# A change to a kernel

A Trainium2 kernel in raw Bass. Each change is traced through the code before it is run; then its result is given, and at the end why.

## The inputs

From the reference program:

~~~python
D_MODEL = 1024
BATCH = 1
SEQ = 256
DEPTH = 2
N_MIXERS = 2
N_ATTN_LAYERS = (DEPTH + 1) // 2
N_HGRN_LAYERS = DEPTH // 2
ATT_HEADS = 16
ATT_HEAD_DIM = 64
ATT_KV_HEADS = 2
Q_LORA_RANK = 256
IDX_HEADS = 8
IDX_DIM = 128
INDEX_TOPK = 256
Q_BLOCK = 128
ATT_KV_DIM = ATT_KV_HEADS * ATT_HEAD_DIM
ATT_IN_DIM = Q_LORA_RANK + 2 * ATT_KV_DIM + IDX_DIM + IDX_HEADS
HGRN_EXPAND = 128
HGRN_HEADS = D_MODEL // HGRN_EXPAND
HGRN_F_DIM = HGRN_HEADS * HGRN_EXPAND
HGRN_V_DIM = D_MODEL // HGRN_HEADS
HGRN_CHUNK = 64
HGRN_IN_DIM = 2 * HGRN_F_DIM + D_MODEL + D_MODEL
D_FF = -(-8 * D_MODEL // (3 * 256)) * 256
ROPE_THETA = 500000.0
ATT_ROT_DIM = ATT_HEAD_DIM // 4
IDX_ROT_DIM = IDX_DIM // 4
DEEPNORM_ALPHA = (2 * DEPTH) ** 0.25
DEEPNORM_BETA = (8 * DEPTH) ** -0.25
LN_EPS = 1e-5
RMS_EPS = 1e-6
DEPTH_2 = 1
CHUNK = 64
GLA_HEADS = 4
GLA_DK = 128
GLA_DV = 256
GLA_LOWRANK = 16
GLA_GATE_TEMP = 16.0
MLA_HEADS = 8
MLA_Q_LORA = 384
MLA_KV_LORA = 256
MLA_NOPE = 128
def setup_inputs(seed=0):
    out = dict(first_inputs(seed))
    for name, value in second_inputs(seed + 1).items():
        if name != "x":
            out[name + "_2"] = value
    return out
def setup_inputs(seed=0):
    import zlib
    import numpy as np
    out = dict(_drawn_inputs(seed))
    spreads = {}
    factors = {'att_g_cq': 7.5,
     'att_g_ik': 7.673,
     'att_b_ik': 8.0,
     'hgrn_g_norm': 7.647,
     'gla_norm_2': 27.536,
     'q_norm_2': 8.0,
     'kv_norm_2': 8.0,
     'b_gate_2': 8.0,
     'post_mix_norm_2': 3.307,
     'pre_ffn_norm_2': 3.423,
     'post_ffn_norm_2': 17.106,
     'b_a2_2': 3.976}
    for name, (base, spread) in spreads.items():
        noise = np.random.default_rng([zlib.crc32(name.encode()), seed]).standard_normal(out[name].shape)
        drawn = base * np.exp(spread * noise) if base else spread * noise
        out[name] = __import__('jax').numpy.asarray(drawn.astype(out[name].dtype))
    for name, factor in factors.items():
        out[name] = (out[name] * factor).astype(out[name].dtype)
    return out
~~~

## The kernel

This version passes the check below. Parts that the changes do not touch are left out, as marked.

~~~python
import math
import numpy as np
import concourse.bass as bass
from concourse import mybir
from contextlib import ExitStack
F32 = mybir.dt.float32
F32R = mybir.dt.float32r
BF16 = mybir.dt.bfloat16
I32 = mybir.dt.int32
ALU = mybir.AluOpType
ACT = mybir.ActivationFunctionType
AX = mybir.AxisListType
T = 256
D = 1024
P = 128
KD = D // P
# ... lines 17 to 27 left out
CH = 64
NCH = T // CH
LEVELS = [128, 64, 32, 16, 8, 4, 2, 1]
MASKED = [0] + LEVELS[2:]
# ... lines 32 to 34 left out
HX = [("f", 0), ("q", 0), ("g", 0), ("q", 1), ("f", 1), ("q", 2), ("g", 1), ("f", 2), ("q", 3), ("g", 2), ("f", 3), ("g", 3)]
# ... lines 36 to 41 left out
        self.sem, self.n, self.read = sem, 0, {}
    def up(self, k=1):
        self.n += k
        return k
    def now(self):
        return self.n
    def due(self, engine, k=1):
        self.read[id(engine)] = self.read.get(id(engine), 0) + k
        return self.read[id(engine)]
# ... lines 51 to 132 left out
def build(nc, A, out, marks):
    ctx = ExitStack()
    with ctx:
# ... lines 136 to 143 left out
        x_res = sb("x_res", [P, 2, D])
        xh = sb("xh", [P, KD, T], F32R)
        xl = sb("xl", [P, KD, T], F32R)
# ... lines 147 to 149 left out
        gt, inv24, inv_t = cst[:, 0:46], cst[:, 302:326], cst[:, 326:327]
# ... lines 151 to 208 left out
        masked_a = cut(15360, 2, len(MASKED) * CH)
        at_h = cut(16256, 2, 3, P)
        o_sq = cut(17024, 4, P)
        evens = [cut(15104, T), cut(17536, P)]
        lb, one_lb, lb_x = small[:, 84:92], small[:, 92:100], small[:, 100:124]
# ... lines 214 to 228 left out
        ps = ctx.enter_context(nc.psum_tensor("ps", [P, 8, 512], F32))
# ... lines 230 to 234 left out
        act_step, dve_step, pool_step = Signal(sem("act_step")), Signal(sem("dve_step")), Signal(sem("pool_step"))
        def signals(names):
            return [Signal(sem(n)) for n in names.split()]
        consts, reduced, xt_ps, xt_done, xh_done, x_ready, nh_done, nx_ready = signals(
# ... lines 239 to 256 left out
        lb_in, lb_exp, hg_v, f_sig, x_sig, x_done, squared, hg_rs, normed = signals(
            "lb_in lb_exp hg_v f_sig x_sig x_done squared hg_rs normed")
        based, grown, carried, levels_ps, cross_ready, masked_ready, at_ready, av_ps = signals(
# ... lines 260 to 264 left out
        FIRST = dict(marks)
        t_wo, t_ffn0, t_hi, t_hx, t_hwo, t_ffn1 = (FIRST[k] for k in ("wo", "ffn0", "hi", "hx", "hwo", "ffn1"))
# ... lines 267 to 294 left out
        V = nc.vector
        mm = nc.tensor.matmul
# ... lines 297 to 334 left out
        def rows_t(pe, n, t, bank, k_hi, k_lo, start, stop, src=None, halves=(0, 1)):
            low_ready(pe, n)
            s, x = ring(n), slice(t * P, (t + 1) * P)
            high, low = src or (xh, xl)
            for c in halves:
                for k in range(2):
                    o = k * D + c * 512
                    last = mm3(ps[:, bank + c, :], (high[:, k_hi + k, x], low[:, k_lo + k, x]),
                               (wh[:, s, o:o + 512], wl[:, s, o:o + 512]), start and k == 0, stop and k == 1, skip=True)
            return last
# ... lines 345 to 384 left out
        def step(dve, ins):
            ins.then_inc(dve_step.sem, dve_step.up())
            dve.wait_ge(dve_step.sem, dve_step.now())
# ... lines 388 to 468 left out
        def two(x, c):
            return x[:, 2 * c:2 * c + 2, :]
        def bank2(b):
            return ps[:, b, :].rearrange("p (k t) -> p k t", k=2)
# ... lines 473 to 496 left out
        def rope_ps(dve, done, x, cos, sin, half, to, m_ps, m_sb, scale=None):
# ... lines 498 to 654 left out
        def attend_act(act, pairs, scale, outputs):
            def exps(i):
                act.wait_ge(nmx_ready.sem, nmx_ready.due(act))
                for e in range(2):
                    for t, (c0, c1) in enumerate(((0, P), (P, 3 * P))):
                        at = 8 + 8 * (i % 2) + 2 * e + t
                        x = lg[i % 3][:, e, c0:c1]
                        ins = nc.scalar.activation(x, x, ACT.Exp, bias=small[:, at + 4:at + 5], scale=scale,
# ... lines 663 to 677 left out
        def attend_dve(dve, pairs, scale, bias, outputs):
# ... lines 679 to 695 left out
            def normalised(i):
# ... lines 697 to 700 left out
                for e in range(2):
                    for t, (c0, c1) in enumerate(((0, P), (P, 3 * P))):
                        x = lg[i % 3][:, e, c0:c1]
                        w = at + 4 + 2 * e + t
                        ins = V.tensor_scalar(x, x, small[:, w:w + 1], None, ALU.mult)
# ... lines 706 to 720 left out
        def dsa_act(act):
# ... lines 722 to 764 left out
            for c, b in enumerate((1, 3, 6, 7)):
                act.wait_ge(ix_ps.sem, ix_ps.due(act))
                nc.scalar.activation(two(relus[1], c), bank2(b), ACT.Relu).then_inc(relu_done.sem, relu_done.up())
            hi_until(act, 7)
            act.wait_ge(used, 4)
            nc.scalar.activation(kr, bank2(2), ACT.Copy).then_inc(kr_done.sem, kr_done.up())
            act.wait_ge(q_ps.sem, q_ps.due(act))
            for c in range(2):
                last = nc.scalar.activation(q[:, 0, c * 512:(c + 1) * 512], ps[:, 1 + 2 * c, :], ACT.Copy,
                                            scale=small[:, 4:5])
# ... lines 775 to 790 left out
            for c in range(4):
                act.wait_ge(qt_ps.sem, qt_ps.due(act))
                nc.scalar.activation(two(qt, c), bank2(4 + c), ACT.Copy).then_inc(qt_done.sem, qt_done.up())
# ... lines 794 to 798 left out
        def dsa_dve(dve):
# ... lines 800 to 880 left out
            mask = ps[:, 3, 0:3 * P]
# ... lines 882 to 887 left out
            def outputs(i):
                V.tensor_tensor(xl[:, i, :], ps[:, 6 + i % 2, 0:T], xh[:, i, :].bitcast(F32), ALU.subtract
                ).then_inc(x_ready.sem, x_ready.up())
            attend_dve(dve, HEADS // 2, HD ** -0.5, sbias[:], outputs)
        def dsa_pool(pool):
# ... lines 893 to 904 left out
            gp.tensor_tensor(up, m[2], m[3], ALU.add).then_inc(k_rot.sem, k_rot.up())
# ... lines 906 to 916 left out
        def flip_pe(pe, t, bank, src):
            for b in range(2):
                pe.wait_ge(xn_ready.sem, xn_ready.due(pe))
                for k in range(4):
                    c = (4 * b + k) * P
                    last = nc.tensor.transpose(ps[:, bank + b, k * P:(k + 1) * P], src[:, t, c:c + P], ident[:])
                last.then_inc(xt_ps.sem, xt_ps.up())
        def flip_act(act, t, bank):
            for b in range(2):
                act.wait_ge(xt_ps.sem, xt_ps.due(act))
                nc.scalar.activation(xh[:, 4 * b:4 * b + 4, t * P:(t + 1) * P], bank4(bank + b), ACT.Copy
                ).then_inc(xh_done.sem, xh_done.up())
        def flip_dve(dve, t, bank):
            for b in range(2):
                dve.wait_ge(xh_done.sem, xh_done.due(dve))
                to, of = (w[:, 4 * b:4 * b + 4, t * P:(t + 1) * P] for w in (xl, xh))
                V.tensor_tensor(to, bank4(bank + b), of.bitcast(F32), ALU.subtract
                ).then_inc(x_ready.sem, x_ready.up())
# ... lines 935 to 947 left out
        def root_act(act, t, which):
            act.wait_ge(var_ready.sem, var_ready.due(act))
            nc.scalar.activation(log_of(t), var_of(t), ACT.Ln, bias=eps[:, which:which + 1]
            ).then_inc(act_step.sem, act_step.up())
            act.wait_ge(act_step.sem, act_step.now())
            nc.scalar.activation(root_of(t), log_of(t), ACT.Exp, scale=-0.5).then_inc(rs_ready.sem, rs_ready.up())
        def layer_norm_dve(dve, t, bank, g, b_, gains, done):
# ... lines 955 to 966 left out
            for b in range(2):
                c = slice(b * 512, (b + 1) * 512)
                V.scalar_tensor_tensor(out=x_res[:, t, c], in0=ps[:, bank + b, :], scalar=root_of(t),
                                       in1=gain[b_][:, c], op0=ALU.mult, op1=ALU.add).then_inc(done.sem, done.up())
        def rms_add_dve(dve, t, bank, g, gains, done):
# ... lines 972 to 974 left out
            V.scalar_tensor_tensor(out=var_of(t), in0=mean_of(t), scalar=mean_of(t), in1=var_of(t),
                                   op0=ALU.mult, op1=ALU.add).then_inc(var_ready.sem, var_ready.up())
# ... lines 977 to 981 left out
            for b in range(2):
                x = x_res[:, t, b * 512:(b + 1) * 512]
                V.scalar_tensor_tensor(out=x, in0=ps[:, bank + b, :], scalar=root_of(t), in1=x,
                                       op0=ALU.mult, op1=ALU.add).then_inc(done.sem, done.up())
        def pre_act(act, t, bank):
            act.wait_ge(x2_ready.sem, x2_ready.due(act, 2))
            y, x = ps[:, bank:bank + 2, :], wide(x_res[:, t, :])
            nc.scalar.activation(y, x, ACT.Square, accum_out=stat[:, 32 + t:33 + t]).then_inc(act_step.sem, act_step.up())
            act.wait_ge(act_step.sem, act_step.now())
            nc.scalar.activation(stat[:, 34 + t:35 + t], stat[:, 32 + t:33 + t], ACT.Ln, scale=1.0 / D, bias=eps[:, 1:2]
            ).then_inc(act_step.sem, act_step.up())
            act.wait_ge(act_step.sem, act_step.now())
            nc.scalar.activation(stat[:, 36 + t:37 + t], stat[:, 34 + t:35 + t], ACT.Exp, scale=-0.5
            ).then_inc(act_step.sem, act_step.up())
            act.wait_ge(act_step.sem, act_step.now())
            for b in range(2):
                nc.scalar.activation(ps[:, bank + b, :], x_res[:, t, b * 512:(b + 1) * 512], ACT.Copy,
                                     scale=stat[:, 36 + t:37 + t]).then_inc(h2_ready.sem, h2_ready.up())
# ... lines 1000 to 1013 left out
        def ffn_pe(pe, base, G, TP, flip, src=None, after=None):
# ... lines 1015 to 1024 left out
            def turn(p):
                pe.wait_ge(h_mul.sem, mul + 2 * p + 2)
                if p >= 2:
                    pe.wait_ge(h_ready.sem, ready + p - 1)
                for f in range(2):
                    for t in range(2):
                        o = (2 * f + t) * P
                        last = nc.tensor.transpose(ps[:, TP + p % 2, o:o + P], hp[:, p % 2, t, f * P:(f + 1) * P], ident[:])
                last.then_inc(tp_ps.sem, tp_ps.up())
            for i in range(4):
                if i < 2:
                    pe.wait_ge(x_ready.sem, x_ready.due(pe))
# ... lines 1037 to 1046 left out
            for i in range(4):
                if i < 2:
                    pe.wait_ge(x_ready.sem, x_ready.due(pe))
# ... lines 1050 to 1064 left out
            for j in range(PAIRS - 4):
# ... lines 1066 to 1071 left out
                if j == 0:
                    turn(PAIRS - 1)
# ... lines 1074 to 1076 left out
            for j in range(PAIRS - 4, PAIRS):
                if src is hs and j == PAIRS - 1:
                    down(j, 1, (0,))
                    flip_pe(pe, 0, G + 2, src)
# ... lines 1081 to 1083 left out
                if src is x_res and j == PAIRS - 2:
                    flip_pe(pe, 0, G + 2, src)
            h_mul.skip(pe, 2 * PAIRS)
            h_ready.skip(pe, PAIRS)
        def ffn_act(act, base, TP, G):
            nc.scalar.preload_act_table(ACT.Silu)
            mul = h_mul.seen(act)
            def round_up(p):
                act.wait_ge(tp_ps.sem, tp_ps.due(act))
                nc.scalar.activation(hh[:, 2 * p:2 * p + 2, :], bank2(TP + p % 2), ACT.Copy
# ... lines 1094 to 1111 left out
        def ffn_dve(dve, base, TP, G):
            def low(p):
                dve.wait_ge(hh_done.sem, hh_done.due(dve))
                V.tensor_tensor(hl[:, 2 * p:2 * p + 2, :], bank2(TP + p % 2), hh[:, 2 * p:2 * p + 2, :].bitcast(F32),
# ... lines 1116 to 1123 left out
                    ).then_inc(h_mul.sem, h_mul.up())
                if p >= 1:
                    low(p - 1)
            low(PAIRS - 1)
# ... lines 1128 to 1133 stand in the diff
                    pe.wait_ge(x_ready.sem, x_ready.due(pe))
                last = rows_t(pe, t_hi + j, 0, 4, 2 * j, 2 * j, j == 0, j == 3)
                if j == 2:
                    flip_pe(pe, 1, 0, x_res)
            last.then_inc(v0_ps.sem, v0_ps.up())
            for j in range(4):
                if j < 2:
                    pe.wait_ge(x_ready.sem, x_ready.due(pe))
                rows_t(pe, t_hi + j, 1, 6, 2 * j, 2 * j, j == 0, j == 3).then_inc(used, 1)
            def f_tile(j):
                if j:
                    pe.wait_ge(grown.sem, 7 * (j - 1) + 1)
                tile_a(pe, t_hx + HX.index(("f", j)), 0)
            def x_tile(n):
                kind, j = HX_X[n]
                if n >= 2:
                    pe.wait_ge(x_done.sem, n - 1)
                b = 1 + n % 2
                if kind == "q":
                    tile_a(pe, t_hx + HX.index((kind, j)), b)
# ... lines 1154 to 1168 stand in the diff
                for l in range(1, 6):
                    pe.wait_ge(grown.sem, 7 * j + l)
                    pe.wait_ge(carried.sem, 7 * j + l)
# ... lines 1172 to 1183 stand in the diff
                pe.wait_ge(cross_ready.sem, h + 1)
                j, e = h // 2, h % 2
                if e == 0:
                    pe.wait_ge(normed.sem, j)
# ... lines 1188 to 1191 left out
                mm(o_[0], at_h[:, e, 0, :], val[0], start=True, stop=True)
                mm(o_[1], at_h[:, e, 2, :], val[0], start=True, stop=False)
                mm(o_[1], at_h[:, e, 1, :], val[1], start=False, stop=True).then_inc(av_ps.sem, av_ps.up())
            def turn(j):
# ... lines 1196 to 1206 stand in the diff
            pe.wait_ge(hg_v.sem, 4)
            for j in range(2):
                f_tile(j + 1)
                scores(2 * j)
# ... lines 1211 to 1213 left out
                scores(2 * j + 1)
                values(2 * j)
                x_tile(2 * j + 4)
            f_tile(3)
            scores(4)
            values(3)
# ... lines 1220 to 1238 stand in the diff
            turn(3)
            pe.wait_ge(x_ready.sem, x_ready.due(pe))
            out_rows(3, 0).then_inc(y0_ps.sem, y0_ps.up())
# ... lines 1242 to 1248 stand in the diff
        def carry(l, d):
            x = lev[:, l * LEV:l * LEV + 2 * (2 * T + d)]
            return x.rearrange("p (a b d) -> p a b d", a=2, d=d)[:, :, 0:2 * T // d:2, :]
        def total(l):
            at = 2 * T - (2 * T >> (l - 1)) if l else 0
            return ps[:, 3 if l else 0, at:at + (2 * T >> l)]
        def hgrn_act(act):
# ... lines 1256 to 1258 left out
            def sigmoid(n, source, to, done):
                hi_until(act, n + 4)
                act.wait_ge(used, n + 1)
                nc.scalar.activation(to, source, ACT.Exp, scale=-1.0).then_inc(act_step.sem, act_step.up())
                act.wait_ge(act_step.sem, act_step.now())
                nc.scalar.activation(to, to, ACT.Ln, bias=1.0).then_inc(act_step.sem, act_step.up())
# ... lines 1265 to 1271 stand in the diff
                for l in range(1, 8):
                    d = 1 << (l - 1)
                    if l == 1:
                        act.wait_ge(based.sem, j + 1)
                    else:
                        act.wait_ge(grown.sem, 7 * j + l - 1)
                        act.wait_ge(carried.sem, carried.now())
# ... lines 1279 to 1286 stand in the diff
                    at = h % 4 * 2 + t
                    ins = nc.scalar.activation(o_sq[:, h % 2 * 2 + t, :], ps[:, 6, h % 2 * T + t * P:h % 2 * T + (t + 1) * P],
                                               ACT.Square, accum_out=small[:, at:at + 1])
                ins.then_inc(squared.sem, squared.up())
            def roots(j):
                act.wait_ge(squared.sem, 2 * j + 2)
                at = j % 2 * 4
                nc.scalar.activation(small[:, 8 + at:12 + at], small[:, at:at + 4], ACT.Ln, scale=1.0 / P, bias=eps[:, 1:2]
                ).then_inc(act_step.sem, act_step.up())
                act.wait_ge(act_step.sem, act_step.now())
                nc.scalar.activation(small[:, 16 + at:20 + at], small[:, 8 + at:12 + at], ACT.Exp, scale=-0.5
# ... lines 1298 to 1304 stand in the diff
            x_gate(1)
            x_gate(2)
            for j in range(2):
                f_gate(j + 1)
                crossing(2 * j)
# ... lines 1310 to 1313 left out
                crossing(2 * j + 1)
# ... lines 1315 to 1318 left out
            crossing(4)
            squares(3)
            roots(1)
            crossing(5)
# ... lines 1323 to 1334 stand in the diff
            roots(3)
            uppers(3)
            load_gain(act, 0, A["ln_g"][1, 0, :])
            load_gain(act, 1, A["ln_b"][1, 0, :])
        def hgrn_dve(dve):
            V.memset(at_h, 0.0).then_inc(dve_step.sem, dve_step.up())
            for t in range(2):
                if t == 0:
                    dve.wait_ge(v0_ps.sem, v0_ps.due(dve))
                else:
# ... lines 1345 to 1358 stand in the diff
                kind, j = HX_X[n]
                dve.wait_ge(x_sig.sem, n + 1)
                to = hq[:, j % 3, :] if kind == "q" else hgate[:, j, :, :].rearrange("p t c -> p (t c)")
                V.tensor_tensor(to, ps[:, 1 + n % 2, :], sig[:, n % 2, :], ALU.mult).then_inc(x_done.sem, x_done.up())
            def growth(j):
                dve.wait_ge(levels_ps.sem, 2 * j)
                dve.wait_ge(x_done.sem, HX_X.index(("q", j)) + 1)
                V.tensor_scalar(lev[:, 2 * T:4 * T], ps[:, 0, :], -1.0, 1.0, ALU.mult, ALU.add)
                V.tensor_tensor(lev[:, 0:2 * T], hq[:, j % 3, :], ps[:, 0, :], ALU.mult).then_inc(based.sem, based.up())
                dve.wait_ge(based.sem, based.now())
                for l in range(1, 8):
                    d = 1 << (l - 1)
                    if l > 1:
                        dve.wait_ge(grown.sem, grown.now())
                        dve.wait_ge(carried.sem, 7 * j + l - 1)
                    n = 2 * T // (2 * d)
                    by = total(l - 1).rearrange("p (n a) -> p a n", a=2).unsqueeze(3).to_broadcast([P, 2, n, d])
# ... lines 1376 to 1386 stand in the diff
                step(dve, V.tensor_reduce(at_c, masked_a.rearrange("p i (l t) -> p i t l", t=CH), AX.X, ALU.add))
                V.tensor_copy(at_h[0:CH, h % 2, 0:2, 0:CH], at_c[0:CH, :, :])
                V.tensor_copy(at_h[CH:P, h % 2, 0:2, CH:P], at_c[CH:P, :, :]).then_inc(at_ready.sem, at_ready.up())
            def norm(j):
                dve.wait_ge(hg_rs.sem, j + 1)
                dve.wait_ge(x_done.sem, HX_X.index(("g", j)) + 1)
                for e in range(2):
                    for t in range(2):
                        x = hgate[:, j, t, e * P:(e + 1) * P]
                        at = 16 + j % 2 * 4 + 2 * e + t
                        ins = V.scalar_tensor_tensor(out=x, in0=ps[:, 6, e * T + t * P:e * T + (t + 1) * P],
                                                     scalar=small[:, at:at + 1], in1=x, op0=ALU.mult, op1=ALU.mult)
# ... lines 1399 to 1407 stand in the diff
            x_product(1)
            x_product(2)
            for j in range(2):
                if j:
# ... lines 1412 to 1418 stand in the diff
                x_product(2 * j + 3)
                growth(j + 1)
                mask(2 * j + 1)
# ... lines 1422 to 1441 stand in the diff
            lowers(3)
        def boundary_act(act, first, banks, which, double=False):
            for t in range(2):
                hi_until(act, first + 5 + 2 * t)
                root_act(act, t, which)
                if t:
                    hi_until(act, first + 8)
                if double:
                    pre_act(act, t, banks[t])
                if t == 0:
                    hi_until(act, first + 6)
                flip_act(act, t, banks[t])
# ... lines 1454 to 1457 left out
        def layer_norms_dve(dve, last, banks, g, gains, pre=None):
            for t in range(2):
                arrived(dve, t, last)
                layer_norm_dve(dve, t, banks[t], g, g + 1, gains, xn_ready if pre is None else x2_ready)
                flips_dve(dve, t, banks, pre)
        B2_D = 7
        GATES_AT = 15
        def gla_pe(pe, flip):
            def head(o, t, done=False):
                return tile_b(pe, t_rest + o, [(t, 0, ps[:, o, t * T:(t + 1) * T])], done=done,
                              fresh=None if o else (x_ready, 4))
# ... lines 1469 to 1471 left out
            for k in range(KD):
# ... lines 1473 to 1475 left out
                mm3(ps[:, 3, 0:T], (xh[:, k, 0:P], xl[:, k, 0:P]), w, k == 0, k == KD - 1)
            for o in range(4):
                head(o, 1, done=True)
            for o in range(3, GATES_AT):
# ... lines 1480 to 1493 left out
                if o == 4:
                    pe.wait_ge(ha_done.sem, ha_done.due(pe))
                    pe.wait_ge(late_in, 32)
                    for h in range(GH):
                        last = mm(ps[:, 5 + h // 2, h % 2 * T:(h % 2 + 1) * T], wa[:, h * GK:(h + 1) * GK], ha,
# ... lines 1499 to 1503 left out
            def scores(h):
                b = ps[:, 4 + h % 2, :]
                k_ = kdec[:, h, :]
                mm(b[0:CH, 0:T], k_[:, 0:CH], gqh[:, 0, h, :], start=True, stop=True)
                mm(b[CH:P, CH:T], k_[:, CH:P], gqh[:, 1, h, CH:T], start=True, stop=True)
                mm(b[0:CH, T:T + P], k_[:, P:P + CH], gqh[:, 2, h, P:T], start=True, stop=True)
                mm(b[CH:P, T + CH:T + P], k_[:, P + CH:T], gq[:, h, P + CH:T], start=True, stop=True).then_inc(ga_ps.sem, ga_ps.up())
# ... lines 1511 to 1552 left out
        def gla_act(act):
            for o in range(GATES_AT):
                n = t_rest + o
                hi_until(act, n + 4)
                if o == 5:
                    act.wait_ge(z_ps.sem, z_ps.due(act))
                    for h in range(GH):
                        ins = nc.scalar.activation(z[:, h * T:(h + 1) * T],
                                                   ps[:, 5 + h // 2, h % 2 * T:(h % 2 + 1) * T],
                                                   ACT.Identity, bias=gt[:, 32 + h:33 + h])
                    ins.then_inc(z_done.sem, z_done.up())
# ... lines 1564 to 1571 left out
                elif j < 4:
                    nc.scalar.activation(gk[:, 2 * j - 4:2 * j - 2, :], b, ACT.Copy).then_inc(b2_a.sem, b2_a.up())
                else:
                    nc.scalar.activation(two(sg, j - 4), b, ACT.Silu).then_inc(b2_a.sem, b2_a.up())
                if o == 7:
                    act.wait_ge(nz_done.sem, nz_done.due(act))
                    nc.scalar.activation(nz, nz, ACT.Exp).then_inc(act_step.sem, act_step.up())
                    act.wait_ge(act_step.sem, act_step.now())
                    nc.scalar.activation(nz, nz, ACT.Ln, bias=1.0).then_inc(sp_done.sem, sp_done.up())
# ... lines 1581 to 1586 left out
            def gate(j):
                hi_until(act, t_gate + j + 4)
                act.wait_ge(used, t_gate + j + 1)
                for k in range(2):
                    m = 2 * j + k
                    ins = nc.scalar.activation(gates[:, m, :], bank2(j % 3)[:, k, :], ACT.Exp, scale=-1.0,
                                               bias=gt[:, m:m + 1])
                ins.then_inc(b2_a.sem, b2_a.up())
            def sigmoid(c):
                act.wait_ge(b2_a.sem, GATES_AT + 2 * c + 2 - B2_D)
                x = flat(gates[:, 4 * c:4 * c + 4, :])
                nc.scalar.activation(x, x, ACT.Ln, bias=1.0).then_inc(act_step.sem, act_step.up())
                act.wait_ge(act_step.sem, act_step.now())
                nc.scalar.activation(x, x, ACT.Exp, scale=-1.0).then_inc(gates_done.sem, gates_done.up())
# ... lines 1601 to 1604 left out
            def roots(h):
                act.wait_ge(go_mean.sem, go_mean.due(act))
                nc.scalar.activation(g_rs[:, h % 2, :], ps[:, 3, 0:T], ACT.Ln, scale=0.5, bias=eps[:, 1:2]
                ).then_inc(act_step.sem, act_step.up())
                act.wait_ge(act_step.sem, act_step.now())
                nc.scalar.activation(g_rs[:, h % 2, :], g_rs[:, h % 2, :], ACT.Exp, scale=-0.5
                ).then_inc(go_rs.sem, go_rs.up())
            def uppers(h):
                act.wait_ge(xt_done.sem, xt_done.due(act))
                nc.scalar.activation(two(xh, h), two(sg, h), ACT.Copy).then_inc(nh_done.sem, nh_done.up())
# ... lines 1615 to 1629 left out
        def gla_dve(dve):
# ... lines 1631 to 1678 left out
            def weights(h):
                dve.wait_ge(ga_ps.sem, ga_ps.due(dve))
                b, x = ps[:, 4 + h % 2, :], at_g[:, h % 2, :]
                V.tensor_copy(x[0:CH, :], b[0:CH, 0:3 * P]).then_inc(dve_step.sem, dve_step.up())
                V.tensor_copy(x[CH:P, CH:T], b[CH:P, CH:T]).then_inc(dve_step.sem, dve_step.up())
                V.tensor_copy(x[CH:P, T + CH:T + P], b[CH:P, T + CH:T + P]).then_inc(ga_at.sem, ga_at.up())
            weights(0)
            for h in range(GH):
# ... lines 1687 to 1693 left out
                for j in range(2):
                    ins = V.scalar_tensor_tensor(out=sg[:, 2 * h + j, :], in0=y[:, j, :], scalar=gt[:, 36 + j:37 + j],
                                                 in1=sg[:, 2 * h + j, :], op0=ALU.mult, op1=ALU.mult)
                ins.then_inc(xt_done.sem, xt_done.up())
                dve.wait_ge(xt_done.sem, xt_done.now())
            for t in range(2):
                for x in range(2):
                    c = GLR + QL2 + KVL2 + x * HR
                    ins = V.tensor_copy(kx[:, t, x, :].rearrange("p (a b) -> p a b", a=4),
                                        tk[:, t, c:c + HR].unsqueeze(1).to_broadcast([P, 4, HR]))
            ins.then_inc(kx_done.sem, kx_done.up())
            def gated(c):
                dve.wait_ge(used, t_gwo + c + 1)
                V.tensor_tensor(two(ya, c), bank2(4 + c), two(gates, c), ALU.mult).then_inc(ya_done.sem, ya_done.up())
# ... lines 1708 to 1711 left out
            for m in range(5):
                ins = V.tensor_scalar(lat[:, m, :], ps[:, m // 2, m % 2 * T:(m % 2 + 1) * T], gt[:, 38 + m:39 + m],
                                      None, ALU.mult)
            ins.then_inc(xt_done.sem, xt_done.up())
            gated(2)
            gated(3)
        def mla_pe(pe):
            pe.wait_ge(x_ready.sem, x_ready.due(pe))
# ... lines 1720 to 1761 left out
            pe.wait_ge(x_ready.sem, x_ready.due(pe, 2))
            for j in range(4):
                tile_a(pe, t_mwo + j, 4 + j)
            for j in range(4):
                pe.wait_ge(x_ready.sem, x_ready.due(pe))
                last = rows_t(pe, t_out + j, 0, 0, 2 * j, 14 + 2 * j, j == 0, j == 3, (hh, hl))
            last.then_inc(y0_ps.sem, y0_ps.up())
            for j in range(3):
                rows_t(pe, t_out + j, 1, 2, 2 * j, 14 + 2 * j, j == 0, False, (hh, hl)).then_inc(used, 1)
# ... lines 1771 to 1773 left out
            rows_t(pe, t_out + j, 1, 2, 2 * j, 14 + 2 * j, False, True, (hh, hl), (1,)).then_inc(used, 1)
        def mla_act(act):
            for i, (c0, c1) in enumerate(((GLR, GLR + QL2), (GLR + QL2, GLR + QL2 + KVL2))):
                for t in range(2):
                    nc.scalar.activation(flat(lat)[:, 0:c1 - c0], tk[:, t, c0:c1], ACT.Square,
                                         accum_out=small[:, 2 * i + t:2 * i + t + 1]
                    ).then_inc(act_step.sem, act_step.up())
                    act.wait_ge(act_step.sem, act_step.now())
                nc.scalar.activation(small[:, 4 + 2 * i:6 + 2 * i], small[:, 2 * i:2 * i + 2], ACT.Ln,
                                     scale=1.0 / (c1 - c0), bias=eps[:, 1:2]).then_inc(act_step.sem, act_step.up())
                act.wait_ge(act_step.sem, act_step.now())
                nc.scalar.activation(small[:, 4 + 2 * i:6 + 2 * i], small[:, 4 + 2 * i:6 + 2 * i], ACT.Exp, scale=-0.5
                ).then_inc(act_step.sem, act_step.up())
                act.wait_ge(act_step.sem, act_step.now())
                for t in range(2):
                    ins = nc.scalar.activation(tk[:, t, c0:c1], tk[:, t, c0:c1], ACT.Copy,
                                               scale=small[:, 4 + 2 * i + t:5 + 2 * i + t])
                    if (i, t) != (1, 1):
                        ins.then_inc(act_step.sem, act_step.up())
            ins.then_inc(lat_scaled.sem, lat_scaled.up())
# ... lines 1794 to 1796 left out
            nc.scalar.activation(xh[:, 0:5, :], lat, ACT.Copy).then_inc(xh_done.sem, xh_done.up())
# ... lines 1798 to 1804 left out
            def outputs(i):
                nc.scalar.activation(two(xh, i), bank2(6 + i % 2), ACT.Copy).then_inc(oh_done.sem, oh_done.up())
# ... lines 1807 to 1810 left out
            for c in range(4):
                act.wait_ge(xt_done.sem, xt_done.due(act))
                nc.scalar.activation(two(hh, c), bank2(4 + c), ACT.Copy).then_inc(xh_done.sem, xh_done.up())
                if c:
                    hi_until(act, t_out + min(1 + c, 3))
        def mla_dve(dve):
            dve.wait_ge(xh_done.sem, xh_done.due(dve))
            V.tensor_tensor(xl[:, 0:5, :], lat, xh[:, 0:5, :].bitcast(F32), ALU.subtract
            ).then_inc(x_ready.sem, x_ready.up())
# ... lines 1820 to 1848 left out
            for j, vb in enumerate((4, 0)):
                dve.wait_ge(used, t_ukv + j + 1)
                for t in range(2):
                    ins = V.tensor_copy(vm[:, t, j * 512:(j + 1) * 512], ps[:, vb + t, :])
                    if t == 0:
                        ins.then_inc(dve_step.sem, dve_step.up())
                ins.then_inc(m_d.sem, m_d.up())
            V.tensor_copy(small[:, 80:82], small[:, 60:62]).then_inc(m_d.sem, m_d.up())
            def outputs(i):
                V.tensor_tensor(two(xl, i), bank2(6 + i % 2), two(xh, i).bitcast(F32), ALU.subtract
                ).then_inc(x_ready.sem, x_ready.up())
            attend_dve(dve, MH // 2, (MN + MR) ** -0.5, mbias[:], outputs)
            dve.wait_ge(gates_done.sem, 4)
            for c in range(5):
                if c < 4:
                    dve.wait_ge(used, t_mwo + c + 1)
                    V.tensor_tensor(bank2(4 + c), bank2(4 + c), two(gates, 4 + c), ALU.mult
                    ).then_inc(dve_step.sem, dve_step.up())
                    dve.wait_ge(dve_step.sem, dve_step.now())
                    V.tensor_tensor(bank2(4 + c), bank2(4 + c), two(ya, c), ALU.add
                    ).then_inc(xt_done.sem, xt_done.up())
                if c:
                    dve.wait_ge(xh_done.sem, xh_done.due(dve))
                    V.tensor_tensor(hl[:, 12 + 2 * c:14 + 2 * c, :], bank2(3 + c), two(hh, c - 1).bitcast(F32),
                                    ALU.subtract).then_inc(x_ready.sem, x_ready.up())
# ... lines 1874 to 1885 left out
        def finish_sp(sp):
            for t in range(2):
                for c in range(2):
                    x = slice(c * 512, (c + 1) * 512)
                    sp.wait_ge(x2_ready.sem, 9 + 2 * t + c)
                    sp.dma_start(out[0, t * P:(t + 1) * P, x], x_res[:, t, x]).then_inc(stored, 16)
# ... lines 1892 to 1894 left out
        def _(sp):
# ... lines 1896 to 1898 left out
            sp.dma_start(x_res[:], A["x"][0].rearrange("(t p) d -> p t d", p=P)).then_inc(x_in, 16)
# ... lines 1900 to 1903 left out
        def _(act):
# ... lines 1905 to 1911 left out
            boundary_act(act, t_wo, (4, 6), 0)
            load_gain(act, 2, A["ln_g"][0, 1, :])
            load_gain(act, 3, A["ln_b"][0, 1, :])
            ffn_act(act, t_ffn0, 4, 0)
            act.wait_ge(lb_in.sem, lb_in.due(act))
# ... lines 1917 to 1923 stand in the diff
            load_gain(act, 0, A["pre_mix_norm_2"][0, :])
            ffn_act(act, t_ffn1, 0, 4)
            boundary_act(act, t_rest - 4, (6, 4), 0, double=True)
            gla_act(act)
            mla_act(act)
            boundary_act(act, t_out, (0, 2), 1, double=True)
# ... lines 1930 to 1934 left out
        def _(pool):
# ... lines 1936 to 1948 left out
            for c in range(4):
                pool.wait_ge(nh_done.sem, nh_done.due(pool))
                nc.gpsimd.tensor_tensor(two(xl, c), two(sg, c), two(xh, c).bitcast(F32), ALU.subtract
# ... lines 1952 to 1954 left out
        def _(dve):
            setup_dve(dve)
            dsa_dve(dve)
            dve.wait_ge(x_in, 16)
            layer_norms_dve(dve, t_ffn0, (4, 6), 0, 2)
            ffn_dve(dve, t_ffn0, 4, 0)
# ... lines 1961 to 1967 stand in the diff
            mla_dve(dve)
            mixed_dve(dve)
            ffn_dve(dve, t_ffn2, 0, 4)
            finish_dve(dve)
        @block.tensor
        def _(pe):
            dsa_pe(pe)
            ffn_pe(pe, t_ffn0, 0, 4, lambda pe: flip_pe(pe, 1, 6, x_res), x_res)
            hgrn_pe(pe)
            ffn_pe(pe, t_ffn1, 4, 0, lambda pe: flip_pe(pe, 1, 2, x_res), hs)
            gla_pe(pe, lambda pe: flip_pe(pe, 1, 4, hs))
            mla_pe(pe)
            ffn_pe(pe, t_ffn2, 4, 0, lambda pe: flip_pe(pe, 1, 2, hs), after=3)
# ... lines 1981 to 2002 left out
~~~

## The check

Each version is built for the chip and then run in the instruction-level simulator with its race detector on. The run must end, and the outputs must be finite and agree with the reference within bounds. A version can fail by a data race, a semaphore race, a deadlock, NaN or inf, wrong values, a read of memory that it has not written, or a refusal by the build. The simulator fills memory that was never written with NaN and refuses most reads of bytes that still belong to an earlier tile.

## Change 1, to the kernel above

~~~diff
--- before.py
+++ after.py
@@ -1128,6 +1128,9 @@
             tp_ps.skip(dve, PAIRS)
         def flat(x):
             return x.rearrange("p a b -> p (a b)")
+        TURNED = (2, 0, 1, 2)
+        def level_bank(h):
+            return 0 if h == 6 else 4
         def hgrn_pe(pe):
             for j in range(4):
                 if j < 2:
@@ -1154,15 +1157,18 @@
                 else:
                     tile_b(pe, t_hx + HX.index((kind, j)), [(t, 0, ps[:, b, t * T:(t + 1) * T]) for t in range(2)])
             def scores(h):
+                if h == 6:
+                    pe.wait_ge(grown.sem, 22)
+                    pe.wait_ge(x_done.sem, 7)
                 j, e = h // 2, h % 2
                 qs = [lev[:, l * LEV + e * T:l * LEV + (e + 1) * T] for l in range(8)]
                 ks = [lev[:, l * LEV + (2 + e) * T:l * LEV + (3 + e) * T] for l in range(8)]
                 def chunks(column, k_, q_):
                     for c in range(NCH):
                         t = slice(c * CH, (c + 1) * CH)
-                        mm(ps[c % 2 * CH:(c % 2 + 1) * CH, 4 + c // 2, column * CH:(column + 1) * CH], k_[:, t], q_[:, t],
-                           start=True, stop=True)
-                pe.wait_ge(masked_ready.sem, h)
+                        mm(ps[c % 2 * CH:(c % 2 + 1) * CH, level_bank(h) + c // 2, column * CH:(column + 1) * CH],
+                           k_[:, t], q_[:, t], start=True, stop=True)
+                pe.wait_ge(masked_ready.sem, h - 1 if h == 6 else h if h < 6 else 6)
                 pe.wait_ge(based.sem, j + 1)
                 chunks(0, ks[0], hq[:, j % 3, e * T:(e + 1) * T])
                 chunks(6, ks[0], qs[0])
@@ -1172,12 +1178,12 @@
                     chunks(6 - l, ks[l], qs[l])
                 pe.wait_ge(grown.sem, 7 * j + 6)
                 pe.wait_ge(carried.sem, 7 * j + 6)
+                pe.wait_ge(cross_ready.sem, h)
                 for i in range(2):
                     c = 2 * i * CH
-                    mm(ps[0:CH, 4 + i, 7 * CH:8 * CH], ks[6][:, c:c + CH], qs[6][:, c + CH:c + 2 * CH], start=True, stop=True)
+                    mm(ps[0:CH, 7, P + i * CH:P + (i + 1) * CH], ks[6][:, c:c + CH], qs[6][:, c + CH:c + 2 * CH], start=True, stop=True)
                 pe.wait_ge(grown.sem, 7 * j + 7)
                 pe.wait_ge(carried.sem, 7 * j + 7)
-                pe.wait_ge(cross_ready.sem, h)
                 mm(ps[:, 7, 0:P], ks[7][:, 0:P], qs[7][:, P:T], start=True, stop=True).then_inc(levels_ps.sem, levels_ps.up())
             def values(h):
                 pe.wait_ge(at_ready.sem, h + 1)
@@ -1196,11 +1202,11 @@
                 pe.wait_ge(normed.sem, j + 1)
                 for e in range(2):
                     for t in range(2):
-                        last = nc.tensor.transpose(ps[:, j, e * T + t * P:e * T + (t + 1) * P],
+                        last = nc.tensor.transpose(ps[:, TURNED[j], e * T + t * P:e * T + (t + 1) * P],
                                                    hgate[:, j, t, e * P:(e + 1) * P], ident[:])
                 last.then_inc(xt_ps.sem, xt_ps.up())
             def out_rows(j, t):
-                return rows_t(pe, t_hwo + j, t, 2 * t, 2 * j, 2 * j, j == 0, j == 3)
+                return rows_t(pe, t_hwo + j, t, 2 if t else 4, 2 * j, 2 * j, j == 0, j == 3)
             f_tile(0)
             for n in range(3):
                 x_tile(n)
@@ -1220,19 +1226,20 @@
             scores(5)
             x_tile(7)
             values(4)
-            pe.wait_ge(grown.sem, 22)
+            scores(6)
+            pe.wait_ge(x_done.sem, 8)
             turn(0)
-            pe.wait_ge(x_done.sem, 7)
-            turn(1)
-            scores(6)
             values(5)
             scores(7)
-            pe.wait_ge(x_ready.sem, x_ready.due(pe, 2))
+            pe.wait_ge(masked_ready.sem, 7)
+            turn(1)
+            pe.wait_ge(masked_ready.sem, 8)
+            pe.wait_ge(x_ready.sem, x_ready.due(pe))
             out_rows(0, 0)
+            pe.wait_ge(x_ready.sem, x_ready.due(pe))
+            out_rows(1, 0)
             values(6)
-            pe.wait_ge(x_done.sem, 8)
             turn(2)
-            out_rows(1, 0)
             values(7)
             pe.wait_ge(x_ready.sem, x_ready.due(pe))
             out_rows(2, 0)
@@ -1242,7 +1249,7 @@
             for j in range(4):
                 out_rows(j, 1).then_inc(used, 1)
                 if j == 2:
-                    flip_pe(pe, 0, 0, x_res)
+                    flip_pe(pe, 0, 4, x_res)
         def grow(l, d):
             x = lev[:, l * LEV + d:l * LEV + d + 2 * (2 * T - d)]
             return x.rearrange("p (a b d) -> p a b d", a=2, d=d)[:, :, 0::2, :]
@@ -1265,7 +1272,13 @@
                 act.wait_ge(act_step.sem, act_step.now())
                 nc.scalar.activation(to, to, ACT.Exp, scale=-1.0).then_inc(done.sem, done.up())
             def f_gate(j):
-                sigmoid(t_hx + HX.index(("f", j)), ps[:, 0, :], ps[:, 0, :], f_sig)
+                sigmoid(t_hx + HX.index(("f", j)), ps[:, 0, :], ps[:, 0, :], act_step)
+                act.wait_ge(act_step.sem, act_step.now())
+                for e in range(2):
+                    x = ps[:, 0, e * T:(e + 1) * T]
+                    h = 2 * j + e
+                    ins = nc.scalar.activation(x, x, ACT.Identity, bias=lb[:, h:h + 1], scale=one_lb[:, h:h + 1])
+                ins.then_inc(f_sig.sem, f_sig.up())
             def x_gate(n):
                 sigmoid(t_hx + HX.index(HX_X[n]), ps[:, 1 + n % 2, :], sig[:, n % 2, :], x_sig)
             def carries(j):
@@ -1279,8 +1292,9 @@
                     nc.scalar.activation(carry(l, d), carry(l - 1, d), ACT.Copy).then_inc(carried.sem, carried.up())
             def crossing(h):
                 act.wait_ge(levels_ps.sem, h + 1)
-                nc.scalar.activation(at_h[:, h % 2, 2, :], ps[:, 7, 0:P], ACT.Copy
-                ).then_inc(cross_ready.sem, cross_ready.up())
+                nc.scalar.activation(at_h[:, h % 2, 2, :], ps[:, 7, 0:P], ACT.Copy)
+                nc.scalar.activation(at_h[0:CH, h % 2, 0:2, CH:P], ps[0:CH, 7, P:2 * P].rearrange("p (i t) -> p i t", i=2),
+                                     ACT.Copy).then_inc(cross_ready.sem, cross_ready.up())
             def squares(h):
                 act.wait_ge(av_ps.sem, h + 1)
                 for t in range(2):
@@ -1298,7 +1312,8 @@
                 ).then_inc(hg_rs.sem, hg_rs.up())
             def uppers(j):
                 act.wait_ge(xt_ps.sem, xt_ps.due(act))
-                nc.scalar.activation(two(xh, j), bank2(j), ACT.Copy, scale=gt[:, 43:44]).then_inc(xh_done.sem, xh_done.up())
+                nc.scalar.activation(two(xh, j), bank2(TURNED[j]), ACT.Copy, scale=gt[:, 43:44]
+                ).then_inc(xh_done.sem, xh_done.up())
             f_gate(0)
             x_gate(0)
             carries(0)
@@ -1323,12 +1338,12 @@
             carries(3)
             x_gate(7)
             squares(4)
+            crossing(6)
             uppers(0)
-            uppers(1)
-            crossing(6)
             squares(5)
             roots(2)
             crossing(7)
+            uppers(1)
             squares(6)
             uppers(2)
             squares(7)
@@ -1345,14 +1360,8 @@
                     dve.wait_ge(used, t_hi + 4)
                 for c in range(2):
                     V.tensor_copy(hv[:, t, c * 512:(c + 1) * 512], ps[:, 4 + 2 * t + c, :]).then_inc(hg_v.sem, hg_v.up())
-            def decays(j):
+            def totals(j):
                 dve.wait_ge(f_sig.sem, j + 1)
-                for e in range(2):
-                    x = ps[:, 0, e * T:(e + 1) * T]
-                    h = 2 * j + e
-                    last = V.tensor_scalar(x, x, one_lb[:, h:h + 1], lb[:, h:h + 1], ALU.mult, ALU.add)
-                step(dve, last)
-            def totals(j):
                 for l in range(6):
                     step(dve, V.tensor_reduce(total(l + 1), total(l).rearrange("p (n a) -> p n a", a=2), AX.X, ALU.mult))
             def x_product(n):
@@ -1376,11 +1385,10 @@
                     V.tensor_tensor(grow(l, d), grow(l - 1, d), by, ALU.mult).then_inc(grown.sem, grown.up())
             def mask(h):
                 dve.wait_ge(levels_ps.sem, h + 1)
-                V.tensor_tensor(masked_a, ps[:, 4:6, 0:len(MASKED) * CH],
+                b = level_bank(h)
+                V.tensor_tensor(masked_a, ps[:, b:b + 2, 0:len(MASKED) * CH],
                                 lmask[:, :, :].rearrange("p l t -> p (l t)").unsqueeze(1).to_broadcast(
-                                    [P, 2, len(MASKED) * CH]), ALU.mult)
-                V.tensor_copy(at_h[0:CH, h % 2, 0:2, CH:P], ps[0:CH, 4:6, 7 * CH:8 * CH]
-                ).then_inc(masked_ready.sem, masked_ready.up())
+                                    [P, 2, len(MASKED) * CH]), ALU.mult).then_inc(masked_ready.sem, masked_ready.up())
             def place(h):
                 dve.wait_ge(masked_ready.sem, h + 1)
                 at_c = ps[:, 3, 0:2 * CH].rearrange("p (i t) -> p i t", i=2)
@@ -1399,9 +1407,8 @@
                 ins.then_inc(normed.sem, normed.up())
             def lowers(j):
                 dve.wait_ge(xh_done.sem, xh_done.due(dve))
-                V.scalar_tensor_tensor(out=two(xl, j), in0=bank2(j), scalar=gt[:, 43:44], in1=two(xh, j).bitcast(F32),
+                V.scalar_tensor_tensor(out=two(xl, j), in0=bank2(TURNED[j]), scalar=gt[:, 43:44], in1=two(xh, j).bitcast(F32),
                                        op0=ALU.mult, op1=ALU.subtract).then_inc(x_ready.sem, x_ready.up())
-            decays(0)
             totals(0)
             x_product(0)
             growth(0)
@@ -1412,7 +1419,6 @@
                     place(2 * j - 1)
                 mask(2 * j)
                 place(2 * j)
-                decays(j + 1)
                 totals(j + 1)
                 if j:
                     norm(j - 1)
@@ -1422,20 +1428,19 @@
                 x_product(2 * j + 4)
             place(3)
             mask(4)
-            decays(3)
             totals(3)
             norm(1)
             growth(3)
             place(4)
             mask(5)
+            x_product(7)
             place(5)
             mask(6)
+            place(6)
             lowers(0)
+            mask(7)
             lowers(1)
-            place(6)
-            x_product(7)
             norm(2)
-            mask(7)
             place(7)
             lowers(2)
             norm(3)
@@ -1917,7 +1922,7 @@
             nc.scalar.activation(lb_x[:, 0:16], lb_x[:, 0:16], ACT.Exp).then_inc(lb_exp.sem, lb_exp.up())
             boundary_act(act, t_hi - 4, (2, 0), 0)
             hgrn_act(act)
-            boundary_act(act, t_hwo, (0, 2), 0)
+            boundary_act(act, t_hwo, (4, 2), 0)
             load_gain(act, 2, A["ln_g"][1, 1, :])
             load_gain(act, 3, A["ln_b"][1, 1, :])
             act.wait_ge(xn_ready.sem, 12)
@@ -1961,7 +1966,7 @@
             setup_dve2(dve)
             layer_norms_dve(dve, t_hi, (2, 0), 2, 4)
             hgrn_dve(dve)
-            layer_norms_dve(dve, t_ffn1, (0, 2), 0, 6)
+            layer_norms_dve(dve, t_ffn1, (4, 2), 0, 6)
             ffn_dve(dve, t_ffn1, 0, 4)
             layer_norms_dve(dve, t_rest, (6, 4), 2, 9, pre=0)
             gla_dve(dve)
~~~

### Trace

1. Hunks in order.
 - `TURNED = (2, 0, 1, 2)` and `level_bank(h)`: score banks 0/1 for head 6, else 4/5.
 - `scores`: head 6 waits for grown 22 and x_done 7, the masked_ready wait is restated, level 6 moves to bank 7 columns 128:256, and the cross_ready wait moves up.
 - `turn` writes bank TURNED[j]; `out_rows` t=0 moves to banks 4/5.
 - The PE tail is reordered, and the flip of t=0 goes to banks 4/5.
 - `f_gate` does the affine on ACT with Identity; `decays` is removed.
 - `crossing` makes a second copy into at_h; `mask` loses it.
 - `uppers`/`lowers` use TURNED; the ACT and DVE tails are reordered.
 - Both boundaries after hgrn take (4, 2).

2. Decay move. `sigmoid(..., act_step)` increments act_step with its last Exp, and `act.wait_ge(act_step.sem, act_step.now())` precedes Identity. That computes one_lb*x + lb, as the removed multiply and add did, with [P,1] fp32 operands on ACT, which is legal with PSUM. The two Identity calls cover columns 0:256 and 256:512; the second increments f_sig. DVE is in-order, and `totals(j)` waits f_sig j+1. For j=0..3 the count is 1..4. The removed `step` ordered DVE with itself; f_sig replaces it.

3. Who orders lb and one_lb, now read by ACT? `setup_dve2(dve)` stands before `layer_norms_dve(dve, t_hi, (2, 0), 2, 4)`, and ACT passes `var_ready` of that norm inside `boundary_act` before `hgrn_act`. The DVE queue is strict FIFO, so those writes precede. squares/roots write small 0:24, away from 84:100.

4. Bank 0 reuse by f_tile(j): `grown >= 7*(j-1)+1` means growth's reads of ps[:,0,:] and total(0) are over. Levels 2 to 7 read totals in bank 3. This is untouched.

5. Level 6 placement. i=0 writes ps[0:64, 7, 128:192], i=1 writes 192:256; the crossing product writes 0:128. They are disjoint. Each has start=True; clearing bits leaves data, and nothing accumulates. Bank 7's reader is crossing(h-1), and `pe.wait_ge(cross_ready.sem, h)` now precedes the first bank 7 write. The increment sits on the second ACT copy, after both reads. For h=0, hg_v 4 has already drained bank 7.

6. The second ACT copy goes to at_h[0:64, h%2, 0:2, 64:128] from "(i t)", the same shape [64,2,64] as the removed DVE copy. `place` writes 0:64 x 0:64 and 64:128 x 64:128, so no byte is shared. Is values(h-2) finished before it? PE order is values(0) before scores(2), values(4) before scores(6), values(5) before scores(7), and levels_ps comes last in scores. values(h) waits cross_ready h+1 and at_ready h+1, so both parts are present.

7. masked_ready waits. h=0..5 wait h as before. h=6 waits 5 and writes banks 0/1, so mask(5), which reads 4/5, need not be done. Bank 0 is free at grown 22 (7*3+1), bank 1 at x_done 7, since x_tile(6) used 1+6%2=1. h=7 waits 6: mask(5) has read banks 4/5. `mask(6)` reads b=0, so 0:2, 448 columns each, all written by chunks 0..6.

8. turn(0) writes bank 2. x_tile(7) used bank 2; `x_done 8` precedes. turn(1) writes bank 0 after masked_ready 7, when mask(6) has read it. out_rows(0,0) writes 4/5 after masked_ready 8, when mask(7) has read them. turn(2) writes bank 1, also after 8. turn(3) writes bank 2 again: lowers(0) is proven by the first x_ready wait, and uppers(0) is before it. out_rows(j,1) writes 2/3 after the fourth x_ready, lowers(3), with place(7)'s bank 3 use behind it on DVE.

9. Deadlock run.
 - PE: scores5, x_tile7, values4, scores6, x_done 8, turn0, values5, scores7, masked 7, turn1, masked 8, x_ready 1, rows0, x_ready 2, rows1, values6, turn2, values7, rows2, turn3, rows3.
 - ACT: crossing5, carries3, x_gate7, squares4, crossing6, uppers0, squares5, roots2, crossing7, uppers1, squares6, uppers2, squares7, roots3, uppers3.
 - DVE: growth3, place4, mask5, x_product7, place5, mask6, place6, lowers0, mask7, lowers1, norm2, place7, lowers2, norm3, lowers3.
 - x_product7 needs x_gate7, which needs carries3 and x_tile7: available. scores7 needs cross_ready 7 from crossing6, ahead of uppers0. mask7 needs scores7, which needs values5 (place5 done). lowers1 needs uppers1, turn1, masked 7. values6 needs normed 3, so norm2, roots2, squares5: all earlier. values7 needs place7, after norm2. No cycle.

10. Scratch reuse. mask(6) follows place(5), and mask(7) follows place(6); the reduce inside `place` is waited by `step`, so masked_a is free. at_c in bank 3 is used by DVE alone then. place(6) writes at_h slot 0 after levels_ps 7, behind values(4).

11. xh overwritten by uppers(0) while tiles read it? turn(0) follows x_tile(7) on PE, and MATMULs complete in program order, so xt_ps covers it. x_ready waits total 4 for 4 lowers: 1+1+1+1.

12. Boundary (4, 2). y0 is in 4/5 and y1 in 2/3, matching out_rows. flip_pe(0,4) overwrites bank 4+b only after xn_ready for half b, when DVE has read that half. The following `ffn_pe(pe, t_ffn1, 4, 0, ...)` has G=4, so the gate banks now coincide with the flip banks. Could a first gate write hit bank 5 while flip half 1 is still read? The first tile waits one x_ready, draining bank 4; the second waits another, draining bank 5. The bank of the first tile is in lines left out. If tile 0 touches only bank G the wait closes it; a tile touching G+1 would collide. The printed lines do not show such a write.

13. Weight ring. Tile order and the `used` increments on PE are unchanged; x_gate(7) still calls hi_until before the rows, and out_rows for t=0 adds no `used`. uppers(3) still precedes the next hi_until.

14. Weighing: every new bank use in hgrn has a closing wait, and the queues advance. The riskiest access is the t=0 flip into banks 4/5 ahead of ffn1, closed as far as printed by `if i < 2: pe.wait_ge(x_ready.sem, x_ready.due(pe))`. The forecast is a pass; a race on bank 5 is the remaining alternative.

Verdict before the run: it passes the check (chance of passing: 77 in 100).

### Result

The version failed with a data race.

~~~text
RaceCondition: Single-core race (core 0)
WRITE(ps) without proper synchronization with prior op READ(ps) which is DVE instruction #327, but this WRITE is only synchronized with DVE instructions through #326.
Prior Instruction I-2672 : DVE TensorCopy wait:S[dve_step]>=95 out=[dt.float32@arena_set+16256:[[18000, 64], [128, 2], [1, 64]]] in=[dt.float32@ps_set+1536:[[4096, 64], [1, 128]]] 
Current Instruction I-2675 : DVE TensorReduce wait:S[f_sig]>=2 out=[dt.float32@ps_set+1536:[[4096, 128], [1, 256]]] in=[dt.float32@ps_set:[[4096, 128], [2, 256], [1, 2]]] op=AluOpType.mult axis=AxisListType.X  update:S[dve_step]++1
~~~

## Trying a fix

The write is a `TensorReduce` with `f_sig>=2`: the first reduce of `totals(1)`, writing `total(1)`, bank 3 columns 0:256. The prior read, DVE #327, is the first `at_h` copy of `place(0)`, reading `at_c` in bank 3 columns 0:128; the write is synchronized only through #326. `step` inside `place` covers its reduce, not the two copies behind it, and queue order is no completion. The change set this off by removing `decays(j + 1)`, whose `step` waited on a DVE instruction issued after those copies; `f_sig` comes from ACT and does not cover them. A repair can make DVE wait for the last copy, which increments `at_ready`. `totals(2)` after `place(2)` and `totals(3)` after `place(3)` and `mask(4)` have the same gap, so the wait belongs inside `totals`.

~~~diff
--- before.py
+++ after.py
@@ -1363,4 +1363,5 @@
             def totals(j):
                 dve.wait_ge(f_sig.sem, j + 1)
+                dve.wait_ge(at_ready.sem, at_ready.now())
                 for l in range(6):
                     step(dve, V.tensor_reduce(total(l + 1), total(l).rearrange("p (n a) -> p n a", a=2), AX.X, ALU.mult))
~~~

`at_ready.now()` is 0, 1, 3 and 4 in the four calls of `totals`, each counting copies already issued on DVE, so the wait closes all three gaps and cannot add a cycle. Later `place` calls write `at_c` after their own `masked_ready` wait, behind the previous copies. The remaining risk is the reordered tail and the flip into banks 4/5 ahead of the gate tiles; the first tile likely writes only bank 4. That leaves a pass likely. Chance of passing: 82 in 100.

The patched version passed the check.

The pass confirms that the missing completion wait was the only fault the check met; the patched version was not run on a chip. The patch cures it: the copies are complete before `totals` overwrites their source. In `totals(0)` the wait is for 0 and adds nothing. A wait at the end of `place` would also do. The forecast's "likely writes only bank 4" guesses at left-out lines.

## Why change 1 failed

The rule comes from the message: issue order on DVE does not order a write after an earlier read; a completion wait or an explicit drain must. The wait may be on the reading instruction or on a later compute instruction of the same in-order engine.

On a chip, likely only the checker objects. The Trainium skill's VectorE page models an instruction as held until all earlier ones finish when its PSUM input starts in another quadrant than the last PSUM read. The second copy reads from partition 64, the reduce from partition 0. That is a model; not run on a chip.

The trace in hindsight. Step 2 went wrong: "The removed `step` ordered DVE with itself; f_sig replaces it." It checked only the data entering `totals`, not what the removed wait had protected behind it.

The printed order on PE, `f_tile(j + 1)` before `scores(2 * j)`, shows that `f_sig` cannot imply `place(2 * j)`.

Step 10 met the bank and closed it with "at_c in bank 3 is used by DVE alone then", taking one engine as sufficient order. It looked only at the tail. There the order does hold, because each `place(h)` waits for `mask(h)`, which is issued behind the copies of `place(h - 1)`; `totals` has no such wait.

Step 14 weighed "every new bank use in hgrn". The fault lay in an old use of bank 3 that had lost its wait.

Step 12's remaining alternative, a race on bank 5, concerns lines that the patched version keeps unchanged; that version passed the simulator, so the check found no such fault there.

To carry over. When a same-engine completion wait is removed, for instance because its block moves to another engine, list every earlier access on the old engine that the wait covered, and check each against the next writes, and each earlier write against the next reads too; a signal from another engine covers them only if its chain passes through their completion, or through that of a later compute instruction or drain on the old, in-order engine.
